# A change to a kernel

A Trainium2 kernel in raw Bass. Each change is traced through the code before it is run; then its result is given, and at the end why.

## The inputs

From the reference program:

~~~python
D_MODEL = 1024
BATCH = 1
SEQ = 256
DEPTH = 2
N_A = DEPTH // 2
N_B = DEPTH - N_A
GLA_HEADS = 4
GLA_DK = (D_MODEL // 2) // GLA_HEADS
GLA_DV = D_MODEL // GLA_HEADS
GLA_GATE_RANK = 16
GLA_TAU = 16.0
GLA_CHUNK = 64
GLA_COLS = (GLA_HEADS * GLA_DK, GLA_HEADS * GLA_DK, GLA_HEADS * GLA_DV, GLA_HEADS * GLA_DV, GLA_GATE_RANK)
GLA_SPLITS = list(np.cumsum(GLA_COLS)[:-1].tolist())
GLA_IN = int(sum(GLA_COLS))
DIFF_HEADS = 8
DIFF_DH = 64
DIFF_VD = 2 * DIFF_DH
Q_BLOCK = 128
MLP_HIDDEN = 4 * D_MODEL
NORM_EPS = 1e-6
DEPTH_2 = 1
MEM_LEN = 256
EPS = 1e-6
NEG_INF = -1e30
CONV_DIM = D_MODEL
CONV_KERNEL = 31
SSD_INNER = 2 * D_MODEL
SSD_HEAD_DIM = 64
SSD_HEADS = SSD_INNER // SSD_HEAD_DIM
SSD_GROUPS = 4
SSD_STATE = 128
SSD_CONV = 4
SSD_CHUNK = 128
SSD_XBC = SSD_INNER + 2 * SSD_GROUPS * SSD_STATE
ATTN_HEADS = 16
ATTN_KV_HEADS = 4
ATTN_HEAD_DIM = 64
ATTN_DIM = ATTN_HEADS * ATTN_HEAD_DIM
ATTN_KV_DIM = ATTN_KV_HEADS * ATTN_HEAD_DIM
ATTN_WINDOW = 128
def setup_inputs(seed=0):
    out = dict(first_inputs(seed))
    for name, value in second_inputs(seed + 1).items():
        if name != "x":
            out[name + "_2"] = value
    return out
def setup_inputs(seed=0):
    import zlib
    import numpy as np
    out = dict(_drawn_inputs(seed))
    spreads = {}
    factors = {'a_head_norm': 4.422,
     'kv_norm': 6.182,
     'k_norm': 8.0,
     'b_norm': 8.0,
     'b_q_norm': 8.0,
     'b_lambda': 8.0,
     'b_head_norm': 7.392,
     'rel_table_2': 8.0,
     'norm_mix_2': 8.0,
     'gate_bias_2': 8.0,
     'conv_dw_b_2': 8.0,
     'conv_ln_g_2': 8.0,
     'conv_ln_b_2': 25.029,
     'ssd_conv_b_2': 8.0,
     'ssd_D_2': 64.0,
     'ssd_norm_g_2': 8.0,
     'attn_q_norm_2': 8.0,
     'attn_k_norm_2': 8.0,
     'attn_sinks_2': 33.061,
     'norm_xattn_2': 8.0,
     'norm_mem_2': 8.0,
     'xattn_q_norm_2': 8.0,
     'xattn_k_norm_2': 8.0,
     'norm_mlp_2': 6.603}
    for name, (base, spread) in spreads.items():
        noise = np.random.default_rng([zlib.crc32(name.encode()), seed]).standard_normal(out[name].shape)
        drawn = base * np.exp(spread * noise) if base else spread * noise
        out[name] = __import__('jax').numpy.asarray(drawn.astype(out[name].dtype))
    for name, factor in factors.items():
        out[name] = (out[name] * factor).astype(out[name].dtype)
    return out
~~~

## The kernel

This version passes the check below. Parts that the changes do not touch are left out, as marked.

~~~python
from contextlib import ExitStack
import numpy as np
import concourse.bass as bass
from concourse import mybir
F32 = mybir.dt.float32
F32R = mybir.dt.float32r
BF16 = mybir.dt.bfloat16
ALU = mybir.AluOpType
ACT = mybir.ActivationFunctionType
AX = mybir.AxisListType
P = 128
D = 1024
T = 256
KC = D // P
NT = T // P
# ... lines 16 to 18 left out
DIFF_HEADS, DIFF_DH = 8, 64
LAMBDA_INIT = 0.8 - 0.6 * float(np.exp(-0.3))
TAPS, SSD_TAPS = 31, 4
SSD_HEADS, SSD_GROUPS = 32, 4
SWA_HEADS, SWA_KV, SWA_DH = 16, 4, 64
SWA_PAIRS = SWA_HEADS // 2
X_HEADS = 4
# ... lines 26 to 32 stand in the diff
SLABS = CHUNKS // 2
XA_GLA, XA_MLP0, XA_DIFF, XA_MLP1, XA_MIX, XA_MEM, XA_MLP2 = range(7)
XB_GLA, XB_MLP0, XB_DQ, XB_DO, XB_MLP1, XB_CONV, XB_SSD, XB_SWA, XB_MIX, XB_XQ, XB_XO, XB_MLP2 = 0, 1, 5, 6, 7, 11, 12, 14, 15, 16, 17, 18
RING = 4
# ... lines 37 to 43 stand in the diff
    ("a_norm", 8), ("a_head_norm", 2), ("kv_norm", 8), ("b_norm", 8), ("mlp_norm0", 8), ("mlp_norm1", 8),
    ("k_norm", 1), ("b_q_norm", 1), ("b_head_norm", 1), ("norm_mix", 8), ("conv_b", 8), ("ln_g", 8), ("ln_b", 8),
    ("conv_w", KC * TAPS), ("ssd_conv_b", 24), ("ssd_conv_w", 24 * SSD_TAPS), ("ssd_D", 16), ("ssd_norm", 16),
    ("gate_bias", 24), ("swa_q_norm", 1), ("swa_k_norm", 1), ("norm_xattn", 8), ("norm_mem", 8),
    ("xq_norm", 2), ("xk_norm", 2), ("norm_mlp2", 8), ("dt_bias", SSD_HEADS), ("A_log", SSD_HEADS),
    ("sinks", SWA_HEADS), ("b_lambda", 4 * DIFF_DH), ("w_z", KC * GLA_RANK), ("w_dt", KC * SSD_HEADS),
    ("gate_up", 512), ("rel", SWA_HEADS),
]
PCOL, NPAR = {}, 0
for _name, _width in PARAMS:
    PCOL[_name] = NPAR
    NPAR += _width
CONSTS = [("ident", P), ("bones", P), ("upto", P), ("after", P), ("oh", BAND)]
CCOL, NCON = {}, 0
for _name, _width in CONSTS:
    CCOL[_name] = NCON
# ... lines 60 to 62 left out
def program(nc, w_d, par_d, con_d, gm_d, x_d, mem_d, band_d, out_d):
    ctx = ExitStack()
    with ctx:
        def sb(name, shape, dt=F32):
            return ctx.enter_context(nc.sbuf_tensor(name, shape, dt))
        def sem(name):
            return ctx.enter_context(nc.semaphore(name))
# ... lines 70 to 73 left out
        par = sb("par", [P, NPAR])
        con = sb("con", [P, NCON])
        ones = sb("ones", [P, P])
        ident_b = sb("ident_b", [P, P], BF16)
        later_b = sb("later_b", [P, P], BF16)
        eps = sb("eps", [P, 1])
# ... lines 80 to 82 left out
        lnt = sb("lnt", [P, 2, T])
        lnt_tok = sb("lnt_tok", [P, NT])
        rstd = sb("rstd", [P, T])
        rstd_mem = sb("rstd_mem", [P, T])
        rtok = sb("rtok", [P, NT])
        rtok_mem = sb("rtok_mem", [P, NT])
        hn_sqb = sb("hn_sqb", [P, 2, T])
        hn_rb = sb("hn_rb", [P, 2, T])
        gains = sb("gains", [P, 8])
        ARENA = 20480
        arena = sb("arena", [P, ARENA])
        ps = ctx.enter_context(nc.psum_tensor("ps", [P, 8, 512], F32))
# ... lines 95 to 100 left out
        XA, XB = XSet("xa"), XSet("xb")
        def pcol(name, i=0, n=1):
            return par[:, PCOL[name] + i:PCOL[name] + i + n]
        def ccol(name, rows=P, n=P):
            return con[0:rows, CCOL[name]:CCOL[name] + n]
        ident, bones, upto_m, after_m = ccol("ident"), ccol("bones"), ccol("upto"), ccol("after")
# ... lines 107 to 119 left out
        cut = Cut()
# ... lines 121 to 135 left out
        cut = Cut(decayed_at)
# ... lines 137 to 139 left out
        cut = Cut()
        m_relu, m_sq = cut(2, T), cut(2, T)
        cut = Cut(1024)
        d_k, d_q = cut(DIFF_HEADS, T), cut(DIFF_HEADS, T)
        d_v = cut(NT, D)
        d_p = cut(2, 2, T)
# ... lines 146 to 156 stand in the diff
        s_xbc = cut(24, T)
        s_z = cut(16, T)
        gate_b = s_z[:, 0:KC]
# ... lines 160 to 167 left out
        cut = Cut(branch_at)
# ... lines 169 to 178 left out
        cut = Cut(768 + 2048)
# ... lines 180 to 188 left out
        cut = Cut(768 + 2048)
# ... lines 190 to 196 left out
        slab_in = [sem(f"slab_in{i}") for i in range(RING)]
        hi_done = sem("hi_done")
        lo_done = sem("lo_done")
        gemm_done = sem("gemm_done")
        bank_free = sem("bank_free")
        in_done, par_done, con_done, mask_done, mem_in = [sem(n) for n in ("in_done", "par_done", "con_done", "mask_done", "mem_in")]
        set_done, bf_set, pad_set = sem("set_done"), sem("bf_set"), sem("pad_set")
        sq_step = sem("sq_step")
        stat_mm, ln_done, rstd_done = sem("stat_mm"), sem("ln_done"), sem("rstd_done")
# ... lines 206 to 212 stand in the diff
                                         "o", "sq", "n", "r", "on")}
        da = {n: sem("d_" + n) for n in ("s", "max", "p", "a", "t", "at", "o", "sq", "n", "r", "on", "lam", "lame")}
        ca = {n: sem("c_" + n) for n in ("sig", "in", "tap", "mean", "xc", "sq", "var", "r", "norm", "silu")}
        sa = {n: sem("s_" + n) for n in ("tap", "silu", "z", "dt", "dtx", "dta", "dte", "da", "cs", "bias", "x", "xd", "cb", "cbs", "c", "e",
                                         "sc", "y", "yd", "sq", "n", "r", "on", "eb")}
        merged_done = sem("merged_done")
        gate_done = sem("gate_done")
        wa = {n: sem("w_" + n) for n in ("dup", "kd", "s", "ss", "max", "m", "p", "r", "t", "pt", "o")}
        xa = {n: sem("x_" + n) for n in ("sq", "mm", "r", "out", "s", "max", "p", "n", "t", "pt", "o")}
        block = ctx.enter_context(nc.Block())
        def stat_rstd():
# ... lines 224 to 231 stand in the diff
        def _(sp):
            sp.dma_start(H[:], x_d).then_inc(in_done, 16)
            sp.dma_start(par[:], par_d).then_inc(par_done, 16)
            sp.dma_start(con[:], con_d).then_inc(con_done, 16)
# ... lines 236 to 239 left out
            def slab(s, i):
                sp.wait_ge(hi_done, 2 * (s - RING) + 2)
                sp.wait_ge(lo_done, 2 * (s - RING) + 2)
# ... lines 243 to 246 left out
                    slab(RING * r + i, i)
            for s in range(SLABS // RING * RING, SLABS):
                slab(s, s % RING)
# ... lines 250 to 261 stand in the diff
                            pe.wait_ge(X.bf_done, KC * build + k + 1)
                            pe.wait_ge(X.lo_done, KC * build + k + 1)
                        mm(ps[:, bank, 0:T], w_hi[:, s, k], X.hi[:, k], start=k == 0, stop=False)
                        mm(ps[:, bank, 0:T], w_hi[:, s, k], X.lo[:, k], start=False, stop=False)
                        last = mm(ps[:, bank, 0:T], w_lo[:, s, k], X.bf[:, k], start=False, stop=k == KC - 1)
                else:
                    if build is not None:
                        pe.wait_ge(X.bf_done, KC * build + KC)
                        pe.wait_ge(X.lo_done, KC * build + KC)
                    for t in range(NT):
                        at = slice(t * P, (t + 1) * P)
                        for k in range(KC):
                            mm(ps[:, bank, at], X.hi[:, k, at], w_hi[:, s, k], start=k == 0, stop=False)
                            mm(ps[:, bank, at], X.lo[:, k, at], w_hi[:, s, k], start=False, stop=False)
                            last = mm(ps[:, bank, at], X.bf[:, k, at], w_lo[:, s, k], start=False, stop=k == KC - 1)
                last.then_inc(gemm_done, 1)
            def half_chunk(c, j, half, build):
                s, bank = j % HI_SLOTS, j % BANKS
                pe.wait_ge(hi_done, c + 1)
                pe.wait_ge(lo_done, c + 1)
                pe.wait_ge(bank_free, c - BANKS + 1)
                for n in range(2):
                    to = ps[:, bank, n * T:(n + 1) * T]
                    for k in range(4):
                        x, w = 4 * half + k, 4 * n + k
                        if n == 0:
                            pe.wait_ge(XB.bf_done, KC * build + x + 1)
                            pe.wait_ge(XB.lo_done, KC * build + x + 1)
# ... lines 290 to 292 left out
                last.then_inc(gemm_done, 1)
# ... lines 294 to 296 left out
            def stats(nu, tok):
# ... lines 298 to 300 left out
                last = mm(stat_rstd(), ones[:], sumsq[:], start=True, stop=True)
                if tok:
                    for t in range(NT):
                        last = mm(stat_tok()[:, t:t + 1], sumsq[:, t * P:(t + 1) * P], ones[:, 0:1], start=True, stop=True)
                last.then_inc(stat_mm, 1)
            def head_sums(k):
# ... lines 307 to 313 stand in the diff
                    c = c0 + 16 * g
                    for j in range(8):
                        chunk(c + j, o + j, XA, x_build if first and j == 0 else None)
                        if first and j == 0:
                            stats(nu, False)
                    for j in range(8):
                        half_chunk(c + 8 + j, o + j, j // 4, xb_build0 + g)
                group(0, True)
                with pe.Fori(1, HID_GROUPS) as g:
                    group(g, False)
# ... lines 324 to 374 left out
            for h in range(GLA_HEADS + 1):
                if h < GLA_HEADS:
                    b = 4 + h % 2
                    pe.wait_ge(ga["m"], 2 * GLA_HEADS + 1)
                    pe.wait_ge(bank_free, C_GG)
                    if h >= 2:
                        pe.wait_ge(ga["on"], 2 * (h - 1))
# ... lines 382 to 388 left out
                if h:
# ... lines 390 to 393 left out
                    mm(ps[:, 6 + (h - 1) % 2, 0:T], ones[:], g_sq[:, (h - 1) % 2, 1], start=False, stop=True).then_inc(ga["n"], 1)
            chunks(C_GO, 8, XB, XB_GLA)
            mlp(C_M0, XA_MLP0, XB_MLP0, 1)
            for n in range(9):
                if n < 8:
                    chunk(C_DK + n, n, XA, XA_DIFF if n == 0 else None)
                    if n == 0:
# ... lines 401 to 431 stand in the diff
                if u + 1 < 2 * DIFF_HEADS:
                    diff_scores(u + 1)
                b = 6 + h % 2
                pe.wait_ge(da["a"], u + 1)
                if u:
                    pe.wait_ge(da["at"], u)
                if t == 0 and h >= 2:
                    pe.wait_ge(da["on"], h - 1)
# ... lines 440 to 445 stand in the diff
                              start=k == 0, stop=k == t)
# ... lines 447 to 456 stand in the diff
            stats(4, True)
            wdt = par[:, PCOL["w_dt"]:PCOL["w_dt"] + KC * SSD_HEADS].rearrange("p (k r) -> p k r", k=KC)
            for t in range(NT):
                at = slice(t * P, (t + 1) * P)
                for k in range(KC):
                    mm(ps[:, 4, t * SSD_HEADS:(t + 1) * SSD_HEADS], XA.hi[:, k, at].bitcast(F32), wdt[:, k], start=k == 0, stop=False)
# ... lines 463 to 563 left out
            def swa_scores(u):
# ... lines 565 to 569 left out
                for i in range(2):
                    rows = slice(64 * i, 64 * i + 64)
# ... lines 572 to 657 left out
        def _(act):
            A = nc.scalar.activation
# ... lines 660 to 662 left out
            def done(ins):
                ins.then_inc(act_step, 1)
                step[0] += 1
                act.wait_ge(act_step, step[0])
            def cut_hi(c, j):
                if isinstance(c, int) and c >= CHUNKS:
                    return
                if j % 2 == 0:
                    if isinstance(c, int):
                        act.wait_ge(slab_in[j // 2 % RING], 16 * (c // 2 // RING + 1))
                    else:
                        act.wait_ge(slab_in[j // 2 % RING], 2 * (c - j % 8) + 16)
                if not isinstance(c, int) or c >= HI_SLOTS:
                    act.wait_ge(gemm_done, c - HI_SLOTS + 1)
                nc.scalar.copy(w_hi[:, j % HI_SLOTS].rearrange("p k n -> p (k n)"),
                               raw[:, j // 2 % RING, j % 2]).then_inc(hi_done, 1)
            def operand(X, build, k, src, gain=None):
                if gain is None:
                    nc.scalar.copy(X.hi[:, k], src).then_inc(X.hi_done, 1)
                    nc.scalar.copy(X.bf[:, k], src).then_inc(X.bf_done, 1)
                else:
                    A(X.hi[:, k], src, ACT.Copy, scale=gain).then_inc(X.hi_done, 1)
                    A(X.bf[:, k], src, ACT.Copy, scale=gain).then_inc(X.bf_done, 1)
            def rms(nu, to, to_tok=None):
# ... lines 687 to 690 left out
                if to_tok is not None:
                    A(to_tok[:], lnt_tok[:], ACT.Exp, scale=-0.5)
                A(to[:], lnt[:, 0], ACT.Exp, scale=-0.5).then_inc(rstd_done, 1)
            def head_sq(k, c, src):
                act.wait_ge(bank_free, c + 1)
                if k >= 2:
                    act.wait_ge(hn_mm, k - 1)
# ... lines 698 to 704 stand in the diff
                A(hn_rb[:, k % 2], lnt[:, k % 2], ACT.Exp, scale=-0.5).then_inc(hn_r, 1)
            def residual(c0, X, build, gain):
                for n in range(8):
                    cut_hi(c0 + n + AHEAD, c0 + n + AHEAD)
                    if X is not None:
                        act.wait_ge(bank_free, c0 + n + 1)
                        operand(X, build, n, H[:, n], pcol(gain, n))
            def mlp(c0, m, nu, X, build, gain):
                o = c0 % 8
                def hidden(g, j):
                    act.wait_ge(sq_done, 32 * m + 8 * g + j + 1)
                    operand(XB, None, j, m_sq[:, j % 2])
                def group(g, first, last):
                    c = c0 + 16 * g
                    for j in range(8):
                        cut_hi(c + j + AHEAD, o + j + AHEAD)
                        if first and j == 0:
                            rms(nu, rstd)
                        if j:
                            hidden(g, j - 1)
                    for j in range(8):
                        cut_hi(c + 8 + j + AHEAD, o + j + AHEAD)
                        if j == 0:
                            hidden(g, 7)
                        if last and X is not None and j >= 4:
                            act.wait_ge(bank_free, c + 8 + j + 1)
                            for n in (2 * j - 8, 2 * j - 7):
                                operand(X, build, n, H[:, n], pcol(gain, n))
                group(0, True, False)
                with act.Fori(1, HID_GROUPS - 1) as g:
                    group(g, False, False)
                group(HID_GROUPS - 1, False, True)
# ... lines 737 to 766 left out
            for h in range(GLA_HEADS + 2):
# ... lines 768 to 772 left out
                if 1 <= h <= GLA_HEADS:
# ... lines 774 to 776 left out
                    if i >= 2:
                        act.wait_ge(ga["on"], 2 * (i - 1))
                    A(g_ro[:, i % 2], lnt[:, i % 2], ACT.Exp, scale=-0.5).then_inc(ga["r"], 1)
                if h >= 2:
                    i = h - 2
                    act.wait_ge(ga["on"], 2 * i + 2)
# ... lines 783 to 786 left out
            act.wait_ge(gemm_done, C_DK)
            for k in range(KC):
                operand(XB, XB_DQ, k, H[:, k], pcol("b_norm", k))
            for n in range(9):
                if n < 8:
                    cut_hi(C_DK + n + AHEAD, C_DK + n + AHEAD)
                    if n == 0:
                        rms(2, rstd, rtok)
# ... lines 795 to 848 stand in the diff
            rms(4, rstd, rtok)
            act.wait_ge(sa["dtx"], 1)
            done(A(s_small[:, 1], s_small[:, 0], ACT.Abs))
            done(A(s_small[:, 2], s_small[:, 1], ACT.Exp, scale=-1.0))
            A(s_small[:, 4, 0:SSD_HEADS], pcol("A_log", 0, SSD_HEADS), ACT.Exp)
            A(s_small[:, 3], s_small[:, 2], ACT.Ln, bias=one[:, 0:1]).then_inc(sa["dta"], 1)
            def conv_gate(i):
                act.wait_ge(bank_free, C_CONV + 2 * i + 2)
# ... lines 857 to 863 left out
            def xbc_silu(n):
                act.wait_ge(sa["tap"], SSD_TAPS * (n + 1))
                A(s_xbc[:, n], s_tap[:, n % 2], ACT.Silu, bias=pcol("ssd_conv_b", n)).then_inc(sa["silu"], 1)
# ... lines 867 to 872 left out
            with act.Fori(0, 2) as r:
                for j in range(9):
                    if j < 8:
                        cut_hi(C_Z + 8 * r + j + AHEAD, C_Z + j + AHEAD)
                    if j:
                        act.wait_ge(bank_free, C_Z + 8 * r + j)
# ... lines 879 to 884 left out
            for k in range(KC):
                ins = A(c_in[:, k, 0:T], c_out[:, k], ACT.Square)
# ... lines 887 to 905 left out
            def ssd_group(g):
                for i in range(3):
# ... lines 908 to 911 left out
                    ins = nc.scalar.copy(s_cb[:, i], ps[:, 7, i * P:(i + 1) * P])
                ins.then_inc(sa["cbs"], 1)
                for q in range(2):
                    for t in range(NT):
# ... lines 916 to 919 left out
                        for i in range(4):
                            h = t * SSD_HEADS + 8 * g + 4 * q + i
                            ins = A(s_e[:, n % 2, i * P:(i + 1) * P], ps[:, 5, i * P:(i + 1) * P], ACT.Exp, bias=s_small[:, 7, h:h + 1])
# ... lines 923 to 926 left out
                    for ch in range(2):
                        ins = A(s_eb[:, ch], ps[:, 2 + ch, T:T + P], ACT.Exp)
# ... lines 929 to 975 left out
            for u in range(2 * SWA_PAIRS):
# ... lines 977 to 982 left out
                for i in range(2):
                    ins = nc.scalar.copy(w_pt[:, u % 2, i, 0:(t + 1) * P], ps[:, 6, 2 * i * P:(2 * i + t + 1) * P])
# ... lines 985 to 1038 left out
            def x_exp(h):
# ... lines 1040 to 1042 left out
                for t in range(NT):
                    ins = A(x_p[:, h % 2, t], ps[:, 4 + h % 2, t * T:(t + 1) * T], ACT.Exp, bias=x_st[:, h % 2, t:t + 1],
# ... lines 1045 to 1047 left out
            for h in range(X_HEADS):
# ... lines 1049 to 1053 left out
                nc.scalar.copy(x_pt[:, h % 2].rearrange("p a b -> p (a b)"), ps[:, 6, :]).then_inc(xa["pt"], 1)
# ... lines 1055 to 1059 left out
            for n in range(KC):
                act.wait_ge(bank_free, C_M2 + 60 + n // 2 + 1)
# ... lines 1062 to 1064 left out
        def _(dve):
            V = nc.vector
            TT, TS, STT = V.tensor_tensor, V.tensor_scalar, V.scalar_tensor_tensor
            step = [0]
            def done(ins):
                ins.then_inc(dve_step, 1)
                step[0] += 1
                dve.wait_ge(dve_step, step[0])
            def cut_lo(c, j):
                if isinstance(c, int) and c >= CHUNKS:
                    return
# ... lines 1076 to 1084 stand in the diff
                if gain is None:
# ... lines 1086 to 1097 stand in the diff
                    c = c0 + n
                    cut_lo(c + AHEAD, c + AHEAD)
                    TT(H[:, n], got(c, c), H[:, n], ALU.add).then_inc(bank_free, 1)
                    if X is not None and n:
                        operand_lo(X, KC * build + n, n - 1, H[:, n - 1], pcol(gain, n - 1))
                if X is not None:
                    operand_lo(X, KC * build + 8, 7, H[:, 7], pcol(gain, 7))
            def head_out(k, x, gain):
                dve.wait_ge(hn_r, k + 1)
                STT(x, x, gain, hn_rb[:, k % 2], ALU.mult, ALU.mult).then_inc(hn_out, 1)
            def mlp(c0, m, nu, xb_build0, X, build, gain):
                o = c0 % 8
                def group(g, first, last):
                    c = c0 + 16 * g
                    n0 = KC * (xb_build0 + g)
                    for j in range(8):
                        cut_lo(c + j + AHEAD, o + j + AHEAD)
                        if first and j == 0:
                            dve.wait_ge(rstd_done, nu + 1)
                        i = 32 * m + 8 * g + j
                        if not isinstance(i, int) or i >= 2:
                            dve.wait_ge(sq_done, i - 1)
                        STT(m_relu[:, j % 2], got(c + j, o + j), 0.0, rstd[:], ALU.max, ALU.mult).then_inc(bank_free, 1)
                        if j:
                            operand_lo(XB, n0 + j, j - 1, m_sq[:, (j - 1) % 2])
                    for j in range(8):
                        cut_lo(c + 8 + j + AHEAD, o + j + AHEAD)
                        if j == 0:
                            operand_lo(XB, n0 + 8, 7, m_sq[:, 1])
                        n = 2 * (j % 4)
                        dve.wait_ge(gemm_done, c + 8 + j + 1)
                        TT(H[:, n:n + 2], ps[:, (o + j) % BANKS, :].rearrange("p (n t) -> p n t", n=2), H[:, n:n + 2],
                           ALU.add).then_inc(bank_free, 1)
                        if last and X is not None and j > 4:
                            for i in (n - 2, n - 1):
                                operand_lo(X, KC * build + i + 1, i, H[:, i], pcol(gain, i))
                    if last and X is not None:
                        for i in (6, 7):
                            operand_lo(X, KC * build + i + 1, i, H[:, i], pcol(gain, i))
                group(0, True, False)
                with dve.Fori(1, HID_GROUPS - 1) as g:
                    group(g, False, False)
                group(HID_GROUPS - 1, False, True)
# ... lines 1141 to 1197 left out
            for h in range(GLA_HEADS + 1):
                if h < GLA_HEADS:
                    dve.wait_ge(ga["r"], h + 1)
                    if h >= 2:
                        dve.wait_ge(XB.bf_done, 2 * (h - 1))
                        dve.wait_ge(XB.lo_done, 2 * (h - 1))
                    for half in range(2):
                        ins = STT(g_on[:, h % 2, half], ps[:, 4 + h % 2, half * T:(half + 1) * T], pcol("a_head_norm", half),
                                  g_ro[:, h % 2], ALU.mult, ALU.mult)
                    done(ins)
                    for half in range(2):
                        TT(g_on[:, h % 2, half], g_on[:, h % 2, half], g_gate[:, 2 * h + half], ALU.mult).then_inc(ga["on"], 1)
# ... lines 1210 to 1221 left out
            V.tensor_reduce(d_lam[:, 0:2], d_lp, AX.X, ALU.add).then_inc(da["lam"], 1)
            for n in range(10):
                if n < 8:
                    cut_lo(C_DK + n + AHEAD, C_DK + n + AHEAD)
                    if n == 0:
                        dve.wait_ge(rstd_done, 3)
# ... lines 1228 to 1268 stand in the diff
                if u >= 2:
                    dve.wait_ge(da["t"], u - 1)
                done(V.reciprocal(st[:, 4:6], st[:, 2:4]))
# ... lines 1272 to 1285 stand in the diff
            for n in range(16):
                c = C_CONV + n
                i = n // 2
                cut_lo(c + AHEAD, c + AHEAD)
# ... lines 1290 to 1294 left out
                if n == 0:
                    dve.wait_ge(sa["dt"], 1)
                    for t in range(NT):
                        at = slice(t * SSD_HEADS, (t + 1) * SSD_HEADS)
                        ins = STT(s_small[:, 0, at], ps[:, 4, at], rtok[:, t:t + 1], pcol("dt_bias", 0, SSD_HEADS), ALU.mult, ALU.add)
                    ins.then_inc(sa["dtx"], 1)
                if n == 1:
                    dve.wait_ge(sa["dta"], 1)
                    done(STT(s_small[:, 5], s_small[:, 0], 0.0, s_small[:, 3], ALU.max, ALU.add))
                    for t in range(NT):
                        at = slice(t * SSD_HEADS, (t + 1) * SSD_HEADS)
                        ins = STT(s_small[:, 6, at], s_small[:, 5, at], -1.0, s_small[:, 4, 0:SSD_HEADS], ALU.mult, ALU.mult)
                    ins.then_inc(sa["da"], 1)
# ... lines 1308 to 1345 left out
            for k in range(KC):
                ins = STT(c_out[:, k], ps[:, 5, 0:T], -1.0 / D, c_out[:, k], ALU.mult, ALU.add)
# ... lines 1348 to 1375 left out
            def ssd_group(g):
# ... lines 1377 to 1388 left out
                for q in range(2):
# ... lines 1390 to 1400 left out
                    for ch in range(2):
                        n = 4 * g + 2 * q + ch
                        STT(s_xbc[:, n], s_xbc[:, n], pcol("ssd_D", n), ps[:, 6, ch * T:(ch + 1) * T], ALU.mult, ALU.add)
                        ins = TT(s_off[:, ch], ps[:, ch, T:T + P], s_eb[:, ch], ALU.mult)
                    done(ins)
                    for ch in range(2):
                        n = 4 * g + 2 * q + ch
                        ins = TT(s_xbc[:, n, P:T], s_xbc[:, n, P:T], s_off[:, ch], ALU.add)
# ... lines 1409 to 1459 left out
            for u in range(2 * SWA_PAIRS):
# ... lines 1461 to 1467 left out
                for i in range(2):
                    x = w_p[:, u % 2, i, 0:(t + 1) * P]
                    ins = TS(x, x, st[:, 12 + i:13 + i], None, ALU.mult)
# ... lines 1471 to 1520 left out
            for h in range(X_HEADS):
# ... lines 1522 to 1526 left out
                for t in range(NT):
                    ins = TS(x_p[:, h % 2, t], x_p[:, h % 2, t], st[:, 4 + t:5 + t], None, ALU.mult)
# ... lines 1529 to 1535 left out
        def _(pool):
# ... lines 1537 to 1557 left out
            def mlp(c0, xb_build0):
                def group(g):
                    for j in range(8):
                        pool.wait_ge(bank_free, c0 + 16 * g + j + 1)
                        pool.wait_ge(XB.lo_done, KC * (xb_build0 + g) + j - 1)
                        pool.wait_ge(XB.bf_done, KC * (xb_build0 + g) + j - 1)
                        G.tensor_tensor(m_sq[:, j % 2], m_relu[:, j % 2], m_relu[:, j % 2], ALU.mult).then_inc(sq_done, 1)
                with pool.Fori(0, HID_GROUPS) as g:
                    group(g)
            G.memset(ones[:], 1.0)
            G.memset(eps[:], EPS)
            G.memset(one[:], 1.0).then_inc(set_done, 1)
            G.memset(g_z, 1.0).then_inc(ga["zs"], 1)
            sum_squares(0, H, in_done, lambda k: 16)
# ... lines 1572 to 1589 stand in the diff
                if u >= 2:
                    pool.wait_ge(wa["ss"], u - 1)
                skew = bass.AP(band_d.tensor, 2 * p * BAND + P - 1 + (1 - t) * P, [[SWA_HEADS * BAND - 1, P], [BAND, 2], [1, nk]])
                pool.dma_start(w_bias[:, u % 2, :, 0:nk], skew).then_inc(band_in[u % 2], 16)
# ... lines 1594 to 1597 left out
def constants():
    i = np.arange(P)
    con = np.zeros((P, NCON), np.float32)
# ... lines 1601 to 1610 left out
    oh = np.zeros((33, BAND), np.float32)
    oh[bucket[inside], np.nonzero(inside)[0]] = 1.0
# ... lines 1613 to 1628 left out
def stream(x):
    def cut(w):
        w = np.asarray(w)
        return [w[:, n * P:(n + 1) * P] for n in range(w.shape[1] // P)]
    def halves(w):
        rows = [np.asarray(w)[i * 512:(i + 1) * 512] for i in range(2)]
        return [np.concatenate([r[:, n * P:(n + 1) * P], r[:, (n + 1) * P:(n + 2) * P]]) for r in rows for n in range(0, KC, 2)]
    def mlp(w1, w2):
        up, out = cut(w1), []
        for g in range(HID_GROUPS):
            out += up[8 * g:8 * g + 8] + halves(w2[g * D:(g + 1) * D])
        return out
    def turns(a, b):
        return [c for pair in zip(a, b) for c in pair]
    a, b = x["a_w_in"][0], x["w_in_2"][0]
    gates = cut(b[:, 8736:11808])
# ... lines 1645 to 1651 stand in the diff
    out += cut(x["w_xkv_2"][0]) + cut(x["w_xq_2"][0]) + cut(x["w_xo_2"][0]) + mlp(x["w_mlp_up_2"][0], x["w_mlp_down_2"][0])
    assert len(out) == CHUNKS
    w = np.empty((SLABS, P, 2, KC, P), np.float32)
# ... lines 1655 to 1657 left out
def parameters(x):
    par = np.zeros((P, NPAR), np.float32)
# ... lines 1660 to 1664 left out
    def rows(v):
# ... lines 1666 to 1689 left out
def kernel(**inputs):
# ... lines 1691 to 1693 left out
    con, masks = constants()
# ... lines 1695 to 1709 left out
~~~

## The check

Each version is built for the chip and then run in the instruction-level simulator with its race detector on. The run must end, and the outputs must be finite and agree with the reference within bounds. A version can fail by a data race, a semaphore race, a deadlock, NaN or inf, wrong values, a read of memory that it has not written, or a refusal by the build. The simulator fills memory that was never written with NaN and refuses most reads of bytes that still belong to an earlier tile.

## Change 1, to the kernel above

~~~diff
--- before.py
+++ after.py
@@ -26,7 +26,7 @@
 HID_GROUPS = 4
 BAND = 3 * P
 C_QK, C_GV, C_GG, C_GO, C_M0 = 0, 8, 16, 24, 32
-C_DK, C_DV, C_DQ, C_DO, C_M1 = 96, 104, 112, 120, 128
+C_DK, C_DVQ, C_DO, C_M1 = 96, 104, 120, 128
 C_CONV, C_XBC, C_Z, C_YA, C_YB0, C_YB1, C_SWA, C_YC, C_MIX = 192, 208, 232, 248, 264, 280, 288, 300, 316
 C_XK, C_XV, C_XQ, C_XO, C_M2 = 324, 332, 340, 348, 356
 CHUNKS = 420
@@ -37,7 +37,8 @@
 AHEAD = 3
 HI_SLOTS = 4
 BANKS = 4
-DIFF_BANKS = (2, 4)
+DIFF_BANK = 4
+DVQ_AHEAD = 6
 SWA_BANKS = (1, 4)
 OUT_BANKS = (7, 3)
 PARAMS = [
@@ -146,11 +147,12 @@
         d_a0 = cut(2, T)
         d_a = cut(2, T)
         d_at = cut(2, T)
-        d_sq, d_ro, d_on = cut(2, T), cut(2, T), cut(2, T)
+        d_sq, d_ro = cut(2, T), cut(2, T)
+        d_on = cut(DIFF_HEADS, T)
         d_st = cut(2, 8)
         d_lam = cut(8)
         d_lp = cut(2, DIFF_DH)
-        w_row = cut(2, BAND)
+        w_row = cut(BAND, rows=SWA_HEADS)
         cut = Cut(0)
         s_small = cut(12, NT * SSD_HEADS)
         merged = cut(KC, T)
@@ -206,7 +208,7 @@
         sq_done = sem("sq_done")
         hn_sq, hn_mm, hn_ln, hn_r, hn_out = [sem("hn_" + n) for n in ("sq", "mm", "ln", "r", "out")]
         out_done = sem("out_done")
-        band_set, band_mm, band_out, band_in = sem("band_set"), sem("band_mm"), [sem("band_out0"), sem("band_out1")], [sem("band_in0"), sem("band_in1")]
+        band_set, band_mm, band_out, band_in = sem("band_set"), sem("band_mm"), sem("band_out"), [sem("band_in0"), sem("band_in1")]
         dve_step = sem("dve_step")
         act_step = sem("act_step")
         ga = {n: sem("g_" + n) for n in ("z", "zs", "logit", "abs", "sp", "la", "d", "e", "qk", "s", "m", "silu",
@@ -224,8 +226,10 @@
             return ps[:, 6, 0:T]
         def stat_tok():
             return ps[:, 6, T:T + NT]
-        def diff_scores_at(u):
-            return ps[:, DIFF_BANKS[u % 2]:DIFF_BANKS[u % 2] + 2, :]
+        def head_sums_at(k):
+            return ps[:, 2 if DIFF_HEADS <= k < 2 * DIFF_HEADS else 4 + k % 2, 0:T]
+        def diff_scores_at():
+            return ps[:, DIFF_BANK:DIFF_BANK + 2, :]
         def swa_scores_at(u):
             return ps[:, SWA_BANKS[u % 2]:SWA_BANKS[u % 2] + 2, :]
         @block.sync
@@ -250,12 +254,12 @@
         @block.tensor
         def _(pe):
             mm = nc.tensor.matmul
-            def chunk(c, j, X, build, token_major=False):
-                s, bank = j % HI_SLOTS, j % BANKS
+            def chunk(c, j, X, build, token_major=False, banks=BANKS):
+                s, bank = j % HI_SLOTS, j % banks
                 pe.wait_ge(hi_done, c + 1)
                 pe.wait_ge(lo_done, c + 1)
-                if not isinstance(c, int) or c >= BANKS:
-                    pe.wait_ge(bank_free, c - BANKS + 1)
+                if not isinstance(c, int) or c >= banks:
+                    pe.wait_ge(bank_free, c - banks + 1)
                 if not token_major:
                     for k in range(KC):
                         if build is not None:
@@ -307,7 +311,9 @@
                 pe.wait_ge(hn_sq, k + 1)
                 if k >= 2:
                     pe.wait_ge(hn_ln, k - 1)
-                mm(ps[:, 4 + k % 2, 0:T], bones, hn_sqb[:, k % 2], start=True, stop=True).then_inc(hn_mm, 1)
+                if DIFF_HEADS < k < 2 * DIFF_HEADS:
+                    pe.wait_ge(hn_ln, k)
+                mm(head_sums_at(k), bones, hn_sqb[:, k % 2], start=True, stop=True).then_inc(hn_mm, 1)
             def mlp(c0, x_build, xb_build0, nu):
                 o = c0 % 8
                 def group(g, first):
@@ -401,31 +407,33 @@
                         stats(2, True)
                 if n:
                     head_sums(n - 1)
-            for h in range(SWA_HEADS):
-                if h % 2 == 0:
-                    chunk(C_DV + h // 2, h // 2, XA, None, token_major=True)
-                if h >= 2:
-                    pe.wait_ge(band_set, h - 1)
-                mm(ps[:, 6 + h % 2, 0:BAND], par[0:33, PCOL["rel"] + h:PCOL["rel"] + h + 1].to_broadcast([33, P]),
-                   con[0:33, CCOL["oh"]:CCOL["oh"] + BAND], start=True, stop=True).then_inc(band_mm, 1)
-            for n in range(9):
-                if n < 8:
-                    chunk(C_DQ + n, n, XB, XB_DQ if n == 0 else None)
-                if n:
-                    head_sums(8 + n - 1)
+            mm(ps[0:SWA_HEADS, 7, 0:BAND], par[0:33, PCOL["rel"]:PCOL["rel"] + SWA_HEADS], con[0:33, CCOL["oh"]:CCOL["oh"] + BAND],
+               start=True, stop=True).then_inc(band_mm, 1)
+            def v_or_q(i):
+                if i < 2 * DIFF_HEADS:
+                    c = C_DVQ + i
+                    if i % 2 == 0:
+                        chunk(c, c, XA, None, token_major=True, banks=2)
+                    else:
+                        chunk(c, c, XB, XB_DQ if i == 1 else None, banks=2)
+                if i % 2 == 0 and 2 <= i <= 2 * DIFF_HEADS:
+                    head_sums(DIFF_HEADS + i // 2 - 1)
             def diff_scores(u):
                 h, t = u // 2, u % 2
-                if u >= 2:
-                    pe.wait_ge(da["p"], u - 1)
-                s = diff_scores_at(u)
+                pe.wait_ge(hn_out, DIFF_HEADS + h + 1)
+                if u:
+                    pe.wait_ge(da["p"], u)
+                s = diff_scores_at()
                 for c in range(2):
                     rows = slice(64 * c, 64 * c + 64)
                     mm(s[:, c, 0:(t + 1) * P], d_q[rows, h, t * P:(t + 1) * P], d_k[rows, h, 0:(t + 1) * P],
                        start=True, stop=False)
                     last = mm(s[:, c, t * P:(t + 1) * P], ident_b[:], later_b[:], start=False, stop=True)
                 last.then_inc(da["s"], 1)
-            pe.wait_ge(hn_out, 16)
+            for i in range(DVQ_AHEAD):
+                v_or_q(i)
             pe.wait_ge(bf_set, 2)
+            pe.wait_ge(band_set, 1)
             diff_scores(0)
             for u in range(2 * DIFF_HEADS):
                 h, t = u // 2, u % 2
@@ -440,6 +448,7 @@
                 for k in range(t + 1):
                     last = nc.tensor.transpose(ps[:, b, k * P:(k + 1) * P], d_a[:, u % 2, k * P:(k + 1) * P], ident)
                 last.then_inc(da["t"], 1)
+                v_or_q(DVQ_AHEAD + u)
                 pe.wait_ge(da["at"], u + 1)
                 for k in range(t + 1):
                     last = mm(ps[:, b, T + t * P:T + (t + 1) * P], d_v[:, k, h * P:(h + 1) * P], d_at[:, u % 2, k * P:(k + 1) * P],
@@ -447,10 +456,14 @@
                 last.then_inc(da["o"], 1)
                 if t == 0 and h:
                     pe.wait_ge(da["sq"], h)
-                    mm(ps[:, h % 2, T:2 * T], ones[:], d_sq[:, (h - 1) % 2], start=True, stop=True).then_inc(da["n"], 1)
+                    if h >= 2:
+                        pe.wait_ge(da["r"], h - 1)
+                    mm(ps[:, 3, 0:T], ones[:], d_sq[:, (h - 1) % 2], start=True, stop=True).then_inc(da["n"], 1)
             pe.wait_ge(da["sq"], DIFF_HEADS)
-            mm(ps[:, DIFF_HEADS % 2, T:2 * T], ones[:], d_sq[:, (DIFF_HEADS - 1) % 2], start=True, stop=True).then_inc(da["n"], 1)
+            pe.wait_ge(da["r"], DIFF_HEADS - 1)
+            mm(ps[:, 3, 0:T], ones[:], d_sq[:, (DIFF_HEADS - 1) % 2], start=True, stop=True).then_inc(da["n"], 1)
             pe.wait_ge(da["r"], DIFF_HEADS)
+            pe.wait_ge(bank_free, C_DO)
             chunks(C_DO, 8, XB, XB_DO)
             mlp(C_M1, XA_MLP1, XB_MLP1, 3)
             chunk(C_CONV, C_CONV, XA, XA_MIX)
@@ -698,7 +711,7 @@
                 A(hn_sqb[:, k % 2], src, ACT.Square).then_inc(hn_sq, 1)
             def head_rstd(k):
                 act.wait_ge(hn_mm, k + 1)
-                A(lnt[:, k % 2], ps[:, 4 + k % 2, 0:T], ACT.Ln, bias=eps[:, 0:1], scale=1.0 / 64).then_inc(hn_ln, 1)
+                A(lnt[:, k % 2], head_sums_at(k), ACT.Ln, bias=eps[:, 0:1], scale=1.0 / 64).then_inc(hn_ln, 1)
                 act.wait_ge(hn_ln, k + 1)
                 if k >= 2:
                     act.wait_ge(hn_out, k - 1)
@@ -795,54 +808,63 @@
                     head_sq(n, C_DK + n, d_k[:, n])
                 if n:
                     head_rstd(n - 1)
-            for n in range(8):
-                cut_hi(C_DV + n + AHEAD, C_DV + n + AHEAD)
-            for n in range(9):
-                if n < 8:
-                    cut_hi(C_DQ + n + AHEAD, C_DQ + n + AHEAD)
-                    head_sq(8 + n, C_DQ + n, d_q[:, n])
-                if n:
-                    head_rstd(8 + n - 1)
             act.wait_ge(da["lam"], 1)
             A(d_lam[:, 2:4], d_lam[:, 0:2], ACT.Exp).then_inc(da["lame"], 1)
+            act.wait_ge(band_mm, 1)
+            nc.scalar.copy(w_row, ps[0:SWA_HEADS, 7, 0:BAND]).then_inc(band_set, 1)
+            act.wait_ge(band_set, 1)
+            act.dma_start(band_d.rearrange("p h b -> h p b"), w_row.unsqueeze(1).to_broadcast([SWA_HEADS, P, BAND])).then_inc(band_out, 16)
+            def v_or_q(i):
+                if i < 2 * DIFF_HEADS:
+                    cut_hi(C_DVQ + i + AHEAD, C_DVQ + i + AHEAD)
+                h = i // 2 - 1
+                if 0 <= h < DIFF_HEADS:
+                    if i % 2 == 0:
+                        head_sq(DIFF_HEADS + h, C_DVQ + 2 * h + 1, d_q[:, h])
+                    else:
+                        head_rstd(DIFF_HEADS + h)
+            def diff_rstd(i):
+                act.wait_ge(da["n"], i + 1)
+                done(A(lnt[:, i % 2], ps[:, 3, 0:T], ACT.Ln, bias=eps[:, 0:1], scale=1.0 / P))
+                if i >= 2:
+                    act.wait_ge(da["on"], i - 1)
+                A(d_ro[:, i % 2], lnt[:, i % 2], ACT.Exp, scale=-0.5).then_inc(da["r"], 1)
+            def diff_operand(i):
+                act.wait_ge(da["on"], i + 1)
+                act.wait_ge(gemm_done, C_DVQ + 2 * DIFF_HEADS)
+                operand(XB, XB_DO, i, d_on[:, i])
             def diff_exp(u):
                 t = u % 2
                 act.wait_ge(da["max"], u + 1)
                 if u >= 2:
                     act.wait_ge(da["a"], u - 1)
                 for c in range(2):
-                    ins = A(d_p[:, u % 2, c, 0:(t + 1) * P], diff_scores_at(u)[:, c, 0:(t + 1) * P], ACT.Exp,
+                    ins = A(d_p[:, u % 2, c, 0:(t + 1) * P], diff_scores_at()[:, c, 0:(t + 1) * P], ACT.Exp,
                             bias=d_st[:, u % 2, c:c + 1], accum_out=d_st[:, u % 2, 2 + c:3 + c])
                 ins.then_inc(da["p"], 1)
+            for i in range(DVQ_AHEAD):
+                v_or_q(i)
             diff_exp(0)
             for u in range(2 * DIFF_HEADS):
                 h, t = u // 2, u % 2
-                if u + 1 < 2 * DIFF_HEADS:
-                    diff_exp(u + 1)
                 act.wait_ge(da["t"], u + 1)
                 if u >= 2:
                     act.wait_ge(da["o"], u - 1)
                 nc.scalar.copy(d_at[:, u % 2, 0:(t + 1) * P], ps[:, 6 + h % 2, 0:(t + 1) * P]).then_inc(da["at"], 1)
+                if u + 1 < 2 * DIFF_HEADS:
+                    diff_exp(u + 1)
+                v_or_q(DVQ_AHEAD + u)
                 if t == 1:
                     act.wait_ge(da["o"], u + 1)
                     if h >= 2:
                         act.wait_ge(da["n"], h - 1)
                     A(d_sq[:, h % 2], ps[:, 6 + h % 2, T:2 * T], ACT.Square).then_inc(da["sq"], 1)
                 if t == 0 and h:
-                    i = h - 1
-                    act.wait_ge(da["n"], i + 1)
-                    done(A(lnt[:, i % 2], ps[:, (i + 1) % 2, T:2 * T], ACT.Ln, bias=eps[:, 0:1], scale=1.0 / P))
-                    if i >= 2:
-                        act.wait_ge(da["on"], i - 1)
-                    A(d_ro[:, i % 2], lnt[:, i % 2], ACT.Exp, scale=-0.5).then_inc(da["r"], 1)
-                    act.wait_ge(da["on"], i + 1)
-                    operand(XB, XB_DO, i, d_on[:, i % 2])
-            i = DIFF_HEADS - 1
-            act.wait_ge(da["n"], i + 1)
-            done(A(lnt[:, i % 2], ps[:, (i + 1) % 2, T:2 * T], ACT.Ln, bias=eps[:, 0:1], scale=1.0 / P))
-            A(d_ro[:, i % 2], lnt[:, i % 2], ACT.Exp, scale=-0.5).then_inc(da["r"], 1)
-            act.wait_ge(da["on"], i + 1)
-            operand(XB, XB_DO, i, d_on[:, i % 2])
+                    diff_rstd(h - 1)
+                for i in {11: (0, 1), 12: (2, 3), 13: (4,), 14: (5,), 15: (6,)}.get(u, ()):
+                    diff_operand(i)
+            diff_rstd(DIFF_HEADS - 1)
+            diff_operand(DIFF_HEADS - 1)
             residual(C_DO, XA, XA_MLP1, "mlp_norm1")
             mlp(C_M1, 1, 3, XA, XA_MIX, "norm_mix")
             cut_hi(C_CONV + AHEAD, C_CONV + AHEAD)
@@ -1076,9 +1098,9 @@
                 dve.wait_ge(hi_done, c + 1)
                 TT(w_lo[:, j % HI_SLOTS].rearrange("p k n -> p (k n)"), raw[:, j // 2 % RING, j % 2],
                    w_hi[:, j % HI_SLOTS].rearrange("p k n -> p (k n)").bitcast(F32), ALU.subtract).then_inc(lo_done, 1)
-            def got(c, j):
+            def got(c, j, banks=BANKS):
                 dve.wait_ge(gemm_done, c + 1)
-                return ps[:, j % BANKS, 0:T]
+                return ps[:, j % banks, 0:T]
             def operand_lo(X, n, k, src, gain=None):
                 dve.wait_ge(X.hi_done, n)
                 hi = X.hi[:, k].bitcast(F32)
@@ -1086,12 +1108,12 @@
                     TT(X.lo[:, k], src, hi, ALU.subtract).then_inc(X.lo_done, 1)
                 else:
                     STT(X.lo[:, k], src, gain, hi, ALU.mult, ALU.subtract).then_inc(X.lo_done, 1)
-            def scaled(c, j, to):
-                TT(to, got(c, j), rstd[:], ALU.mult).then_inc(bank_free, 1)
-            def tokens(c, j, to, r):
+            def scaled(c, j, to, banks=BANKS):
+                TT(to, got(c, j, banks), rstd[:], ALU.mult).then_inc(bank_free, 1)
+            def tokens(c, j, to, r, banks=BANKS):
                 dve.wait_ge(gemm_done, c + 1)
                 for t in range(NT):
-                    ins = TS(to[:, t], ps[:, j % BANKS, t * P:(t + 1) * P], r[:, t:t + 1], None, ALU.mult)
+                    ins = TS(to[:, t], ps[:, j % banks, t * P:(t + 1) * P], r[:, t:t + 1], None, ALU.mult)
                 ins.then_inc(bank_free, 1)
             def residual(c0, X, build, gain):
                 for n in range(8):
@@ -1228,41 +1250,34 @@
                     scaled(C_DK + n, n, d_k[:, n])
                 if n >= 2:
                     head_out(n - 2, d_k[:, n - 2], pcol("k_norm"))
-            for h in range(SWA_HEADS):
-                n = h // 2
-                if h % 2 == 0:
-                    cut_lo(C_DV + n + AHEAD, C_DV + n + AHEAD)
-                    tokens(C_DV + n, n, d_v[:, :, n * P:(n + 1) * P], rtok)
-                dve.wait_ge(band_mm, h + 1)
-                if h >= 2:
-                    dve.wait_ge(band_out[h % 2], 16 * (h // 2))
-                V.tensor_copy(w_row[:, h % 2], ps[:, 6 + h % 2, 0:BAND]).then_inc(band_set, 1)
-            for n in range(10):
-                if n < 8:
-                    cut_lo(C_DQ + n + AHEAD, C_DQ + n + AHEAD)
-                    scaled(C_DQ + n, n, d_q[:, n])
-                if n >= 2:
-                    head_out(8 + n - 2, d_q[:, n - 2], gains[:, 2:3])
+            def v_or_q(i):
+                if i < 2 * DIFF_HEADS:
+                    c = C_DVQ + i
+                    h = i // 2
+                    cut_lo(c + AHEAD, c + AHEAD)
+                    if i % 2 == 0:
+                        tokens(c, c, d_v[:, :, h * P:(h + 1) * P], rtok, banks=2)
+                    else:
+                        scaled(c, c, d_q[:, h], banks=2)
+                h = i // 2 - 2
+                if i % 2 == 0 and 0 <= h < DIFF_HEADS:
+                    head_out(DIFF_HEADS + h, d_q[:, h], gains[:, 2:3])
+            for i in range(DVQ_AHEAD):
+                v_or_q(i)
             dve.wait_ge(da["lame"], 1)
             done(TT(d_lam[:, 4:5], d_lam[:, 3:4], d_lam[:, 2:3], ALU.subtract))
             done(TS(d_lam[:, 5:6], d_lam[:, 4:5], -LAMBDA_INIT, None, ALU.add))
             def diff_max(u):
                 t = u % 2
                 dve.wait_ge(da["s"], u + 1)
-                V.tensor_reduce(d_st[:, u % 2, 0:2], diff_scores_at(u)[:, :, 0:(t + 1) * P],
+                V.tensor_reduce(d_st[:, u % 2, 0:2], diff_scores_at()[:, :, 0:(t + 1) * P],
                                 AX.X, ALU.max, negate=True).then_inc(da["max"], 1)
             def diff_head(h):
                 dve.wait_ge(da["r"], h + 1)
-                if h >= 2:
-                    dve.wait_ge(XB.bf_done, KC * XB_DO + h - 1)
-                    dve.wait_ge(XB.lo_done, KC * XB_DO + h - 1)
-                STT(d_on[:, h % 2], ps[:, 6 + h % 2, T:2 * T], gains[:, 3:4], d_ro[:, h % 2], ALU.mult, ALU.mult).then_inc(da["on"], 1)
-                operand_lo(XB, KC * XB_DO + h + 1, h, d_on[:, h % 2])
+                STT(d_on[:, h], ps[:, 6 + h % 2, T:2 * T], gains[:, 3:4], d_ro[:, h % 2], ALU.mult, ALU.mult).then_inc(da["on"], 1)
             diff_max(0)
             for u in range(2 * DIFF_HEADS):
                 h, t = u // 2, u % 2
-                if u + 1 < 2 * DIFF_HEADS:
-                    diff_max(u + 1)
                 st = d_st[:, u % 2]
                 nk = (t + 1) * P
                 dve.wait_ge(da["p"], u + 1)
@@ -1272,14 +1287,20 @@
                 TS(st[:, 6:7], st[:, 5:6], d_lam[:, 5:6], None, ALU.mult)
                 done(TS(d_a0[:, u % 2, 0:nk], d_p[:, u % 2, 0, 0:nk], st[:, 4:5], None, ALU.mult))
                 STT(d_a[:, u % 2, 0:nk], d_p[:, u % 2, 1, 0:nk], st[:, 6:7], d_a0[:, u % 2, 0:nk], ALU.mult, ALU.add).then_inc(da["a"], 1)
+                if u + 1 < 2 * DIFF_HEADS:
+                    diff_max(u + 1)
+                v_or_q(DVQ_AHEAD + u)
                 if t == 0 and h:
                     diff_head(h - 1)
+                for i in {12: (0, 1), 13: (2, 3), 14: (4,), 15: (5,)}.get(u, ()):
+                    operand_lo(XB, KC * XB_DO + i + 1, i, d_on[:, i])
             diff_head(DIFF_HEADS - 1)
+            for i in (6, 7):
+                operand_lo(XB, KC * XB_DO + i + 1, i, d_on[:, i])
             residual(C_DO, XA, XA_MLP1, "mlp_norm1")
             mlp(C_M1, 1, 3, XB_MLP1, XA, XA_MIX, "norm_mix")
             dve.wait_ge(pad_set, 2)
-            for b in range(2):
-                dve.wait_ge(band_out[b], 16 * (SWA_HEADS // 2))
+            dve.wait_ge(band_out, 16)
             def conv_in(i):
                 dve.wait_ge(ca["sig"], i + 1)
                 TT(c_in[:, i, TAPS - 1:], c_in[:, i, TAPS - 1:], c_tmp[:, i % 2], ALU.mult).then_inc(ca["in"], 1)
@@ -1572,18 +1593,14 @@
             residual_squares(1, C_GO)
             mlp(C_M0, XB_MLP0)
             down_squares(2, C_M0)
-            for h in range(SWA_HEADS):
-                pool.wait_ge(band_set, h + 1)
-                pool.dma_start(band_d[:, h], w_row[:, h % 2]).then_inc(band_out[h % 2], 16)
             residual_squares(3, C_DO)
             mlp(C_M1, XB_MLP1)
             down_squares(4, C_M1)
+            pool.wait_ge(band_out, 16)
             G.memset(c_in[:, :, 0:TAPS - 1], 0.0).then_inc(pad_set, 1)
             G.memset(s_pad[:, :, 0:SSD_TAPS - 1], 0.0).then_inc(pad_set, 1)
             pool.wait_ge(bank_free, C_SWA)
             pool.dma_start(x_mem, mem_d).then_inc(mem_in, 16)
-            for b in range(2):
-                pool.wait_ge(band_out[b], 16 * (SWA_HEADS // 2))
             for u in range(2 * SWA_PAIRS):
                 p, t = u // 2, u % 2
                 nk = (t + 1) * P
@@ -1645,7 +1662,8 @@
     conv = cut(b[:, 0:2048])
     ssd = x["w_ssd_out_2"][0]
     out = cut(a[:, 0:3072]) + cut(x["a_w_out"][0]) + mlp(x["mlp_w1"][0], x["mlp_w2"][0])
-    out += cut(x["w_kv"]) + cut(x["b_w_q"][0]) + cut(x["b_w_out"][0]) + mlp(x["mlp_w1"][1], x["mlp_w2"][1])
+    kv = cut(x["w_kv"])
+    out += kv[0:8] + turns(kv[8:16], cut(x["b_w_q"][0])) + cut(x["b_w_out"][0]) + mlp(x["mlp_w1"][1], x["mlp_w2"][1])
     out += turns(conv[0:8], conv[8:16]) + cut(b[:, 4096:7168]) + cut(b[:, 2048:4096])
     out += turns(gates[0:8], cut(x["w_conv_out_2"][0])) + turns(gates[8:16], cut(ssd[0:D])) + cut(ssd[D:])
     out += cut(b[:, 7200:8736]) + turns(gates[16:24], cut(x["w_attn_out_2"][0])) + cut(x["w_mix_out_2"][0])
~~~

### Trace

1. The diff, in order.
 - Constants: `C_DVQ = 104` replaces `C_DV`/`C_DQ`; `DIFF_BANK = 4`; `DVQ_AHEAD = 6`.
 - Arena: `d_on` goes from 2 to 8 heads; `w_row` becomes `cut(BAND, rows=SWA_HEADS)`.
 - `band_out` becomes one semaphore. Head sums 8..15 move to bank 2; scores use banks 4 and 5 only.
 - PE: `chunk` takes `banks`; one band matmul into bank 7; `v_or_q` is woven into the score loop; `da["n"]` sums move to bank 3.
 - ACT: band copy and band DMA, `v_or_q`, `diff_rstd`, `diff_operand`.
 - DVE: `banks` arguments, `v_or_q`, `diff_max` moved later, `operand_lo` delayed.
 - Pool: the band DMAs go, and the wait moves ahead of the memsets. The stream interleaves V and Q.

2. Arena. From 1024: d_k and d_q end at 5120, d_v 7168, d_p 8192, a0/a/at 9728, sq/ro 10752, d_on 12800, st/lam/lp 12952, w_row 13336. That is below 20480. The body of `cut` is left out, so its `rows=` argument cannot be checked.

3. Weight order. `out += kv[0:8] + turns(kv[8:16], cut(x["b_w_q"][0]))` puts V head h at 104+2h and Q head h at 105+2h. All three `v_or_q` take even i as V and odd i as Q. The cuts run on: DK cuts 99..106, `v_or_q` 107..122, `residual(C_DO)` starts at 123. No chunk is cut twice or missed.

4. Banks 0 and 1. Chunk 104 takes bank 0 and waits `bank_free` >= 103; its last user, DK chunk 100, is covered. Chunk 105 takes bank 1 and waits 104. Chunk 112 waits 111, so chunk 110 in the same bank has been read. Chunk 119 waits 118. DVE raises `bank_free` in chunk order, and `got`/`tokens` use `j % 2` as well. `pe.wait_ge(bank_free, C_DO)` (120) closes the return to four banks.

5. Bank 2. Does head sum 8 overwrite DK chunk 102, or a later sum an unread one? Chunk 104 already waited for 103, so chunk 102 was read. For k=9..15 `pe.wait_ge(hn_ln, k)` means the Ln of k-1 is finished. Chunk 122 reuses bank 2 after `hn_out` >= 16, demanded by `diff_scores(14)`, which lies behind Ln 15. ACT reads the same place through `head_sums_at(k)`.

6. Bank 3. Its last chunk is 103, and chunk 105's wait of 104 covers it. For h=2 the wait is `da["r"]` >= 1, and `diff_rstd(0)` raises that after its Ln completed through `done`. The final sum waits 7 and chunk 123 follows `da["r"]` >= 8. Closed.

7. Banks 4 and 5, now single-buffered. `diff_scores(u)` waits `da["p"]` >= u, so the exps of u-1 are done, and these followed `da["max"]`, so the DVE read is done too. For u=0, `hn_out` >= 9 lies behind all eight DK Ln reads. Both consumers of a score tile are covered.

8. The band. The matmul takes 33 rows, stationary [33,16], 384 output columns: 1536 bytes, inside one bank, partitions 0..15. ACT copies it to `w_row`, raises `band_set`, waits for it and then issues the DMA. PE waits `band_set` >= 1 before unit 2's transposes can reach bank 7. The source repeats each row 128 times by a zero step, which the Trainium skill allows in a DMA source; dim 0 alone walks partitions. The destination `h p b` view names each element once and matches the skewed read's row of `SWA_HEADS * BAND`.

9. Can `w_row` be overwritten under the DMA? MLP1 uses 0..1023 of the arena. DVE and Pool both wait `band_out` >= 16 before the conv stage, and ACT's gating follows `bank_free` counts DVE raises after its wait. Pool's wait also precedes the skew reads.

10. Deadlock, first trips. PE i=0..5 issues chunks 104..109 with head sums 8 (i=2) and 9 (i=4). Sum 8 needs `hn_sq` 9: ACT i=2, after `bank_free` 106, from DVE i=1. Sum 9 needs `hn_ln` 9: ACT i=3. DVE `head_out(8)` at i=4 needs `hn_r` 9, given at ACT i=3. `diff_scores(0)` then meets `hn_out` 9. ACT's earlier `band_mm` wait is met because PE issues that matmul before `v_or_q(0)`.

11. Unit 0. PE: scores 1 after `p` 1, transposes, chunk 110, then sum 10. Sum 10 needs ACT `v_or_q(6)`, which comes after copying `at` and `diff_exp(1)`. That needs `max` 2, which DVE issues straight after `a` 1, on scores 1 already issued. No cycle. PE then meets `at` 1.

12. Middle and late units. `diff_scores(2h)` is issued at u=2h-1 and needs `head_out(8+h)`, done at DVE i=2h+4, that is u=2h-2. For h=7: DVE u=12, needed at u=13. Its `hn_r` comes from ACT i=17 (u=11), its sum from PE i=16 (u=10). At u=2, PE's n sum needs `sq` 1 from ACT u=1, then `diff_rstd(0)` and `diff_head(0)` follow. All advance.

13. Is d_v ready for PE at u? Head h uses chunk 104+2h. At u=0 chunk 110 waited 109. From u=10 there are no chunk waits; head 7 needs chunk 118 freed, and `hn_out` >= 16 comes from DVE behind `tokens(118)`. VectorE is strict FIFO by the Trainium skill's queue description, and `head_out(15)` itself waited on a chain running through `bank_free` 120. Closed.

14. XB reuse. Odd chunks read XB until 119, at PE u=9. `diff_operand` waits `gemm_done` >= 120 before writing hi and bf; `operand_lo` waits `hi_done` 48+i+1 after that. Schedule: ACT writes 0,1 at u=11, DVE lo at u=12. ACT u=14 operand 5 needs `on` 6, from DVE u=12. ACT u=15 operand 6 needs `on` 7, from DVE u=14; DVE u=15 needs operand 5 only. The tail: n 8, r 8, on 8, operand 7, lo 6 and 7. No circular wait.

15. `lnt` is now shared between interleaved `head_rstd` and `diff_rstd`, both on ACT. Each Ln is waited for (`hn_ln` or `done`) before its Exp, and the next Ln into the same slot comes behind further waits, such as the next `hn_ln` or `da["n"]`, that cover that Exp. `d_ro` reuse waits `on` >= i-1. `d_sq` reuse waits `n`. `d_st` columns 2:4 are rewritten by exp u+1 only after `a` >= u. Each closes.

16. Weighing. The riskiest new access is the XB rewrite for `XB_DO` while Q chunks stream; `act.wait_ge(gemm_done, C_DVQ + 2 * DIFF_HEADS)` closes it. Single-bank head sums are closed by `pe.wait_ge(hn_ln, k)`. No fault was found; what remains is the unseen `cut` and the broadcast DMA source. The forecast is a pass.

Verdict before the run: it passes the check (chance of passing: 83 in 100).

### Result

The version passed the check.

## Why change 1 passed

A near version failed with a data race:

~~~text
RaceCondition: Single-core race (core 0)
WRITE(arena) without proper synchronization with prior op READ(arena) that updates band_out to 16, but this WRITE only waited on band_out >= 0. The prior op is SDMA packets on HWDGE queue of Activation (qActDynamicHW) engines 0,1,2,3,4,5,6,7,8,9,10,11,12,13,14,15 (#0 on engine 0).
Prior Instruction I-11673 : ACT DMACopy wait:S[band_set]>=1 out=[dt.float32@band_set:[[384, 16], [6144, 128], [1, 384]]] in=[dt.float32@arena_set+12952:[[20480, 16], [0, 128], [1, 384]]] queue=qActDynamicHW mode=Copy oob_is_err=True cce_op=AluOpType.bypass single_packet=False ant_dge_precooked=True  update:S[band_out]+=16
[cut]
~~~

From that version to this one:

~~~diff
--- before.py
+++ after.py
@@ -1597,9 +1597,9 @@
             mlp(C_M1, XB_MLP1)
             down_squares(4, C_M1)
+            pool.wait_ge(band_out, 16)
             G.memset(c_in[:, :, 0:TAPS - 1], 0.0).then_inc(pad_set, 1)
             G.memset(s_pad[:, :, 0:SSD_TAPS - 1], 0.0).then_inc(pad_set, 1)
             pool.wait_ge(bank_free, C_SWA)
             pool.dma_start(x_mem, mem_d).then_inc(mem_in, 16)
-            pool.wait_ge(band_out, 16)
             for u in range(2 * SWA_PAIRS):
                 p, t = u // 2, u % 2
~~~

The easiest place to break was the end of `w_row`'s life. The band copy is now one Activation DMA that reads `w_row` from the arena, at element 12952 in the message. The conv stage lays other buffers over the same arena.

Pool clears two later buffers, `c_in` and `s_pad`, early; the lines that place them are left out. Nothing else printed makes Pool wait for that DMA before the memsets: `dve.wait_ge(band_out, 16)` holds DVE, and `down_squares(4, C_M1)` follows other work. `pool.wait_ge(band_out, 16)` ahead of the memsets is what orders them after the read.

The near version differs only in having that wait after `pool.dma_start(x_mem, mem_d)`. Its message says a write to `arena` waited on `band_out >= 0` while the Activation DMA's read raises it to 16. The writer is cut off; likely it is one of the two memsets.

The rule is the message's: an engine's write over bytes that a DMA reads must be ordered after that DMA's completion. The Trainium skill agrees that only the full 16 shows all engines done.

The earlier kernel also ran the memsets before Pool's final `band_out` wait, but with `w_row` elsewhere. The conv layout is left out, so what protected it cannot be read here.

On a chip. No chip run of this version is shown, and a pass in the simulator leaves that open.

The trace in hindsight. The forecast was right. Step 9 decided it: it asks whether `w_row` can be overwritten under the DMA and answers with the `band_out` waits on DVE and Pool. Step 1 had noted that Pool's wait moved ahead of the memsets, but step 9 never names `c_in` or `s_pad`, and step 16 ranks the XB rewrite as the riskiest access instead.



Step 2's sum of 12952 matches the message's read address, and the printed source and destination patterns match step 8. The pass settles, for the simulator, the open doubts about `cut` with `rows=` and the broadcast source. Step 9's claim about ACT rests partly on left-out conv lines.

To carry over. When a DMA that reads a shared arena moves to another queue and its buffer moves too, check that each engine that later overwrites those bytes first waits on the DMA's semaphore, or on a count that another engine raises after its own wait on it, early memsets included.
